# A change to a kernel

A Trainium2 kernel in raw Bass. Each change is traced through the code before it is run; then its result is given, and at the end why.

## The inputs

From the reference program:

~~~python
D_MODEL = 1024
BATCH = 1
SEQ = 256
DEPTH = 1
HEAD_DIM = D_MODEL // 8
DN_HEADS = 4
DN_DK = HEAD_DIM
DN_DV = HEAD_DIM
DN_CONV = 4
DN_CHUNK = 64
FOX_HEADS = 4
FOX_HD = HEAD_DIM
FOX_BLOCK = 128
MOE_EXPERTS = 32
MOE_TOPK = 4
MOE_FF = D_MODEL
MOE_BLOCK = 128
SWIGLU_LIMIT = 7.0
SWIGLU_ALPHA = 1.702
N_MOD = 6
RMS_EPS = 1e-6
L2_EPS = 1e-6
DN_QKV = DN_HEADS * (2 * DN_DK + DN_DV)
DN_W = DN_HEADS * DN_DV
FOX_W = FOX_HEADS * FOX_HD
IN_SIZES = (DN_QKV, DN_W, DN_HEADS, DN_HEADS, 3 * FOX_W, FOX_HEADS, D_MODEL, D_MODEL)
N_IN = sum(IN_SIZES)
kernel_name = "hybrid_deltanet_fox_moe_adaln"
_drawn_inputs = setup_inputs
def setup_inputs(seed: int = 0) -> dict:
    key = jax.random.key(seed)
    ks = jax.random.split(key, 24)
    f32 = jnp.float32
    nrm = jax.random.normal
    x = nrm(ks[0], (BATCH, SEQ, D_MODEL), f32)
    c = nrm(ks[1], (BATCH, D_MODEL), f32)
    w_ada = nrm(ks[2], (DEPTH, D_MODEL, N_MOD * D_MODEL), f32) * (0.5 * D_MODEL ** -0.5)
    b_ada = 0.02 * nrm(ks[3], (DEPTH, N_MOD * D_MODEL), f32)
    g_norm1 = 1.0 + 0.02 * nrm(ks[4], (DEPTH, D_MODEL), f32)
    w_in = nrm(ks[5], (DEPTH, D_MODEL, N_IN), f32) * D_MODEL ** -0.5
    conv_w = nrm(ks[6], (DEPTH, DN_CONV, DN_QKV), f32) * DN_CONV ** -0.5
    a_log = jnp.log(jax.random.uniform(ks[7], (DEPTH, DN_HEADS), f32, 1.0, 16.0))
    dt = jnp.exp(jax.random.uniform(ks[8], (DEPTH, DN_HEADS), f32, math.log(1e-3), math.log(1e-1)))
    dt_bias = jnp.log(jnp.expm1(dt))
    g_onorm = 1.0 + 0.02 * nrm(ks[9], (DEPTH, DN_DV), f32)
    b_fgate = jax.random.uniform(ks[10], (DEPTH, FOX_HEADS), f32, 1.0, 4.0)
    w_o_delta = nrm(ks[11], (DEPTH, DN_W, D_MODEL), f32) * DN_W ** -0.5
    w_o_fox = nrm(ks[12], (DEPTH, FOX_W, D_MODEL), f32) * FOX_W ** -0.5
    w_out = nrm(ks[13], (DEPTH, D_MODEL, D_MODEL), f32) * D_MODEL ** -0.5
    g_norm2 = 1.0 + 0.02 * nrm(ks[14], (DEPTH, D_MODEL), f32)
    w_router = nrm(ks[15], (DEPTH, D_MODEL, MOE_EXPERTS), f32) * D_MODEL ** -0.5
    b_router = 0.01 * nrm(ks[16], (DEPTH, MOE_EXPERTS), f32)
    w_gate_up = nrm(ks[17], (DEPTH, MOE_EXPERTS, D_MODEL, 2 * MOE_FF), f32) * D_MODEL ** -0.5
    b_gate_up = 0.01 * nrm(ks[18], (DEPTH, MOE_EXPERTS, 2 * MOE_FF), f32)
    w_down = nrm(ks[19], (DEPTH, MOE_EXPERTS, MOE_FF, D_MODEL), f32) * MOE_FF ** -0.5
    b_down = 0.01 * nrm(ks[20], (DEPTH, MOE_EXPERTS, D_MODEL), f32)
    g_final = 1.0 + 0.02 * nrm(ks[21], (D_MODEL,), f32)
    return {"x": x, "c": c, "w_ada": w_ada, "b_ada": b_ada, "g_norm1": g_norm1, "w_in": w_in,
            "conv_w": conv_w, "a_log": a_log, "dt_bias": dt_bias, "g_onorm": g_onorm, "b_fgate": b_fgate,
            "w_o_delta": w_o_delta, "w_o_fox": w_o_fox, "w_out": w_out, "g_norm2": g_norm2,
            "w_router": w_router, "b_router": b_router, "w_gate_up": w_gate_up, "b_gate_up": b_gate_up,
            "w_down": w_down, "b_down": b_down, "g_final": g_final}
def setup_inputs(seed=0):
    import zlib
    import numpy as np
    out = dict(_drawn_inputs(seed))
    spreads = {}
    factors = {'g_norm1': 2.874,
     'g_onorm': 4.882,
     'b_gate_up': 55.644,
     'b_down': 64.0,
     'g_final': 7.412,
     'g_norm2': 6.842,
     'b_router': 7.585}
    for name, (base, spread) in spreads.items():
        noise = np.random.default_rng([zlib.crc32(name.encode()), seed]).standard_normal(out[name].shape)
        drawn = base * np.exp(spread * noise) if base else spread * noise
        out[name] = __import__('jax').numpy.asarray(drawn.astype(out[name].dtype))
    for name, factor in factors.items():
        out[name] = (out[name] * factor).astype(out[name].dtype)
    return out
~~~

## The kernel

This version passes the check below. Parts that the changes do not touch are left out, as marked.

~~~python
from contextlib import ExitStack
import concourse.bass as bass
from concourse import mybir
F32 = mybir.dt.float32
U32 = mybir.dt.uint32
F32R = mybir.dt.float32r
ALU = mybir.AluOpType
ACT = mybir.ActivationFunctionType
AX = mybir.AxisListType
P = 128
BIG = 1e30
def mask_columns():
    kept = [("ident", P), ("iota_slot", 64), ("iota_expert", 32), ("rms_eps", 1), ("ones", P), ("before", P),
            ("bias_row", 64), ("fold", 32)]
    early = [("cum_chunk", P), ("suffix_chunk", P), ("cum_all_ones", 2 * P),
             ("outside_strict", P), ("outside_incl_t", P), ("fox_open", P), ("fox_outside", P)]
# ... lines 17 to 19 left out
        at, d = 0, {}
# ... lines 21 to 25 left out
def layer_kernel(nc, x, c, w_ada, b_ada, g_norm1, w_in, conv_w, a_log, dt_bias, g_onorm, b_fgate,
                 w_o_delta, w_o_fox, w_out, g_norm2, w_router, b_router, w_gate_up, b_gate_up,
                 w_down, b_down, g_final, kept_masks, early_masks, out):
    T, D = x.shape[1], x.shape[2]
    KD = D // P
    TT = T // P
    HD = g_onorm.shape[1]
    H = a_log.shape[1]
    CH = 64
    NCH = T // CH
    E = w_router.shape[2]
# ... lines 37 to 44 left out
    UNIT = 2048
    NSTREAM = 8
    LEVELS = 6
# ... lines 48 to 54 left out
    (KEPT, NKEPT), (EARLY, NEARLY) = mask_columns()
    with ExitStack() as ctx:
# ... lines 57 to 59 left out
        kept_at = -(-nc.sbuf_base // 32) * 32
# ... lines 61 to 65 left out
        ps = ctx.enter_context(nc.psum_tensor("ps", [P, 8, 512], F32))
        def rounded(name, at, n):
            return nc.alloc_sbuf_tensor_at(name, [P, n], F32R, offset=at)[:, :]
        sems = {}
        def S(name):
            if name not in sems:
                sems[name] = ctx.enter_context(nc.semaphore(name))
            return sems[name]
        flat = ring[:, :, :].rearrange("p u n -> p (u n)")
        def arena(at, n):
            return flat[:, NSTREAM * UNIT + at:NSTREAM * UNIT + at + n]
        def keep(at, n):
            return kept[:, at:at + n]
# ... lines 79 to 85 stand in the diff
        up_a = keep(7680, 512)
        sig_a = act_t = keep(8192, 512)
# ... lines 88 to 94 left out
        mod = keep(o + 128, 48)
# ... lines 96 to 101 left out
        xg = keep(o + 2793, 1024).rearrange("p (k c) -> p k c", k=KD)
        assert o + 2793 + 1024 <= PERSIST
# ... lines 104 to 115 stand in the diff
        mod_rows = keep(8704, 512)
        small_t = keep(9216, 256)
# ... lines 118 to 144 stand in the diff
        w_t = dec_a
        state = Lm[:, 0]
# ... lines 147 to 154 stand in the diff
        def em(name, w=None):
# ... lines 156 to 163 left out
        s12 = sm(24).rearrange("p (t c) -> p t c", t=TT)
        alog_b, dt_b, fg_b = sm(4), sm(4), sm(4)
        beta = sm(8).rearrange("p (t h) -> p t h", t=TT)
        y8, ab8, e8, u8, l8, g8 = [sm(16).rearrange("p (t h) -> p t h", t=TT) for _ in range(6)]
        ea = sm(4)
        cums = sm(48).rearrange("p (a t h) -> p a t h", a=3, t=TT)
        bx = sm(8).rearrange("p (t h) -> p t h", t=TT)
        kdf = sm(8).rearrange("p (t h) -> p t h", t=TT)
        eg = sm(16).rearrange("p (h n) -> p h n", h=H)
# ... lines 173 to 198 left out
        def vec(name, i=0, n=1):
            return vecs[:, BCVEC[name] + i:BCVEC[name] + i + n]
# ... lines 201 to 207 left out
        def wait_past_first(eng, sem, count):
            if not (isinstance(count, int) and count == 0):
                eng.wait_ge(sem, count)
        def bank(b, a=0, n=512):
            return ps[:, b, a:a + n]
        win3 = w_in[0].rearrange("(k p) n -> p k n", p=P)
        def ada_unit(part, k):
# ... lines 215 to 222 stand in the diff
            return [(name, u, win_unit(col + 256 * u)) for u in us]
        UNITS = ada_part(0) + win_part("dn", 0, range(6))
        UNITS += ada_part(1, (0, 1)) + win_part("fqk", COL_FOX, (0, 1, 2)) + ada_part(1, (2, 3, 4))
        UNITS += win_part("fqk", COL_FOX, (3,)) + ada_part(1, (5,)) + win_part("fv", COL_FOX + 2 * W, (0, 1))
# ... lines 227 to 236 stand in the diff
        SUMMED_NAMES = [f"ada{part}" for part in SUMMED]
        USED_AT = {}
# ... lines 239 to 243 left out
        WHOLE = 1
# ... lines 245 to 256 stand in the diff
        def unit_r(n):
            return lo_slots[n % NSTREAM]
        def unit_arrived(pe, name, i):
            n = UNIT_AT[(name, i)]
            pe.wait_ge(S(f"slot_in{n % NSTREAM}"), 16 * (n // NSTREAM + 1))
            return unit_sb(n)
# ... lines 263 to 267 left out
        def _(sp):
# ... lines 269 to 300 left out
            def load_gu(e, par, v, k0=0, kk=4, refill=False):
                s0 = par * KD + 4 * v + k0
                sp.dma_start(flat[:, s0 * UNIT:(s0 + kk) * UNIT].rearrange("p (k n) -> p k n", k=kk),
                             gu_rows(e, v)[:, k0:k0 + kk, :]).then_inc(
                    expert_chunk_sem(s0 if kk == 2 and not refill else par * KD + 4 * v), 16)
            def dn_rows(e, j):
                return w_down[0, e, j * 4 * P:(j + 1) * 4 * P, :].rearrange("(p k) n -> p (k n)", k=4)
            def load_dn(e, par, j):
                if j == 1:
                    sp.dma_start(flat[:, 18 * UNIT:20 * UNIT], dn_rows(e, 1)).then_inc(S("dn_high_in"), 16)
                elif par == 0:
# ... lines 312 to 329 stand in the diff
            sp.wait_ge(S("ya_ps"), 4)
            load_gu(0, 0, 0, 0, 2)
            load_gu(1, 1, 1, 0, 2)
            sp.wait_ge(S("merged_ready"), 4)
            load_gu(1, 1, 0, 0, 2)
            sp.wait_ge(S("out_ps"), 2)
# ... lines 336 to 341 stand in the diff
            def next_gu(I, i, par, vs=range(2)):
# ... lines 343 to 416 left out
        def _(pe):
            def mm(dst, lhsT, rhs, start, stop):
                return pe.matmul(dst, lhsT, rhs, start=start, stop=stop, skip_group_check=True)
# ... lines 420 to 519 left out
            def project(name, u, ms=(0, 1)):
                n = nproj[0]
                b = n % 2
                if (name, u) in SPLIT:
                    last = project_split(name, u, ms)
                    if ms[-1] == 1:
                        last.then_inc(S("unit_used"), 1)
# ... lines 527 to 531 left out
                for m in ms:
# ... lines 533 to 539 stand in the diff
                    nproj[0] += 1
# ... lines 541 to 551 left out
            last.then_inc(S("small_ps"), 1)
# ... lines 553 to 566 stand in the diff
            last.then_inc(S("cums_ps"), 1)
# ... lines 568 to 587 left out
            for t in range(TT):
                for h in range(H):
# ... lines 590 to 596 stand in the diff
            last.then_inc(S("tok_ps"), 1)
# ... lines 598 to 662 left out
            last.then_inc(S("fox_ps"), 1)
# ... lines 664 to 684 stand in the diff
                            2: lambda: fox_branch(0), 3: lambda: ada_over_rows(2, 6)}
            for n in range(NCH):
# ... lines 687 to 705 left out
                elif n % 2:
                    cols = rows if n == 1 else slice(0, P)
# ... lines 708 to 711 left out
                if n == 2:
                    pe.wait_ge(S("obT_ready"), 1)
                between_vnew[n]()
            pe.wait_ge(S("yb_taken"), 1)
# ... lines 716 to 735 stand in the diff
# ... lines 736 to 743 left out
            def raw_logits(half):
# ... lines 745 to 747 left out
                if half == 1:
# ... lines 749 to 762 stand in the diff
# ... lines 763 to 769 left out
            pe.wait_ge(S("gt2b_ready"), 1)
# ... lines 771 to 927 left out
        def _(act):
# ... lines 929 to 948 left out
            link(A(rstd, bank(5, 0, T), ACT.Ln, scale=1.0 / D, bias=km("rms_eps")))
# ... lines 950 to 960 stand in the diff
                    else:
                        act.wait_ge(S("unit_used"), USED_AT[SPLIT[prev]])
                A(hi_buf_r(n)[:, :, cols], w[:, :, cols], ACT.Copy).then_inc(S("split_hi"), 1)
# ... lines 964 to 976 left out
            def take(name, u):
                n = nproj[0]
                nproj[0] += 1
                ahead = n - WHOLE + 2
                if 2 <= ahead < BEFORE_GATES:
                    split_hi(ahead, 0)
                    split_hi(ahead, 1)
                if name == "dn":
                    return
                act.wait_ge(S("unit_used"), USED_AT[(name, u)])
                src = bank(n % 2).rearrange("p (m n) -> p m n", m=2)
                f = {"z": ACT.Silu, "gates": ACT.Sigmoid}.get(name, ACT.Copy)
                if name == "fv":
                    dst = fv[:, :, 256 * u:256 * u + 256]
                else:
                    dst = {"fqk": fqk, "z": zT, "gates": gates}[name][:, 2 * u:2 * u + 2, :]
                A(dst, src, f).then_inc(S("proj_taken"), 1)
# ... lines 994 to 999 left out
            A(small_t[0:12, :], ps[0:12, 2, 0:T], ACT.Copy).then_inc(S("small_t_ready"), 1)
# ... lines 1001 to 1017 stand in the diff
                    S("qk_sq_ready"), 1)
# ... lines 1019 to 1025 stand in the diff
                last = A(tmp[:, i * 512:(i + 1) * 512], bank(b), ACT.Ln, bias=km("rms_eps"))
            last.then_inc(S("qk_ss_taken"), 1)
            act.wait_ge(S("qk_ss_taken"), 1)
            for half in range(2):
                dst = tmp[:, half * 1024:(half + 1) * 1024]
                A(dst, dst, ACT.Exp, scale=-0.5).then_inc(S("qk_rstd"), 1)
            take("fv", 0)
# ... lines 1033 to 1042 stand in the diff
                split_hi(n, 0)
                split_hi(n, 1)
            take("gates", 0)
            for s in range(1, LEVELS):
# ... lines 1047 to 1054 stand in the diff
                        for h in range(H):
# ... lines 1056 to 1058 left out
                if s == 4:
                    act.wait_ge(S("fox_ps"), 3)
                    A(fox_pt0[:, 0:2, :], ps[:, 2, :].rearrange("p (h n) -> p h n", h=2), ACT.Copy)
                    A(fox_pt0[:, 2:4, :], ps[:, 7, :].rearrange("p (h n) -> p h n", h=2), ACT.Copy).then_inc(
                        S("fox_pt_ready"), 1)
                if s == 5:
# ... lines 1065 to 1086 stand in the diff
                    last = A(u_sb[:, t, h, :], bank(3 + t, h * P, P), ACT.Square,
                             accum_out=oss[:, t, h:h + 1])
# ... lines 1089 to 1095 stand in the diff
                dst = h2tok[:, t, 512 * b:512 * b + 512].rearrange("s (k p) -> s p k", k=4)
                return A(dst, runs_of(bank(2 * t + b)), ACT.Copy)
            for b in range(2):
# ... lines 1099 to 1101 left out
                for t in range(TT):
# ... lines 1103 to 1119 stand in the diff
            for t in range(TT):
# ... lines 1121 to 1173 left out
        def _(dve):
# ... lines 1175 to 1249 left out
            add_rows(1, 3)
# ... lines 1251 to 1278 stand in the diff
            dve.wait_ge(S("cums_taken"), 1)
# ... lines 1280 to 1290 left out
            for half in range(2):
# ... lines 1292 to 1294 left out
                if half == 0:
                    STT(v, v, SCALE, r, ALU.mult, ALU.mult).then_inc(S("unit_qk"), 1)
                else:
                    TTn(v, v, r, ALU.mult).then_inc(S("unit_qk"), 1)
            dve.wait_ge(S("unit_qk"), 2)
            dve.wait_ge(S("cums_ps"), 2)
            for t in range(TT):
                for h in range(H):
                    row = bank(3 + h // 2, (h % 2) * T + t * P, P)
                    STT(dec_l[:, t, h, :], row, cums[:, 0, t, h:h + 1], em("outside_strict"), ALU.subtract, ALU.add)
# ... lines 1305 to 1313 stand in the diff
                           ALU.mult)
# ... lines 1315 to 1320 left out
            for t in range(TT):
                last = per_head(vb[:, t], 3 + t, beta[:, t, :])
# ... lines 1323 to 1329 stand in the diff
                               ALU.mult, ALU.mult)
# ... lines 1331 to 1395 left out
            for n in range(NCH):
                t, r = n // 2, (n % 2) * CH
                rows = slice(r, r + CH)
                if n > 0:
                    dve.wait_ge(S("ws_ps"), n)
                    TTn(vnew[rows, t], u_sb[rows, t], ps[rows, 2, :].rearrange("p (h n) -> p h n", h=H),
                        ALU.subtract).then_inc(S("vnew_ready"), 1)
                if n < 2:
                    add_rows(2, 4 + 2 * n)
                if n < NCH - 1:
# ... lines 1406 to 1408 left out
                    else:
                        for h in range(H):
# ... lines 1411 to 1416 stand in the diff
                        take_yb(0)
# ... lines 1418 to 1427 left out
            link(STT(A2, mod[:, 32:40], 1.0, vec("g2", 0, KD), ALU.add, ALU.mult))
# ... lines 1429 to 1453 stand in the diff
                dve.wait_ge(S("out_ps"), g + 1)
                for m in (2 * g, 2 * g + 1):
                    STT(xT[:, m, :], bank((5, 6, 7, 4)[g], (m % 2) * T, T), mod[:, 16 + m:17 + m],
                        xT[:, m, :], ALU.mult, ALU.add).then_inc(S("x1_ready"), 1)
                if g == 2:
                    dve.wait_ge(S("ss_half"), 1)
                    TS(x1_eps, x1_ss[:, :, 0], 1.0 / D, EPS, ALU.mult, ALU.add).then_inc(S("x1_eps_ready"), 1)
# ... lines 1461 to 1593 left out
            def normed(t, d):
                cols = slice(512 * d, 512 * d + 512)
# ... lines 1596 to 1601 left out
                normed(0, t)
# ... lines 1603 to 1618 stand in the diff
            for half in range(2):
                hi, lo = slice(64 * half, 64 * half + E), slice(64 * half + E, 64 * half + 2 * E)
# ... lines 1621 to 1626 stand in the diff
# ... lines 1627 to 1634 left out
    same = (r // 64) == (q // 64)
# ... lines 1636 to 1649 left out
        for name, (at, w) in d.items():
# ... lines 1651 to 1671 left out
~~~

## The check

Each version is built for the chip and then run in the instruction-level simulator with its race detector on. The run must end, and the outputs must be finite and agree with the reference within bounds. A version can fail by a data race, a semaphore race, a deadlock, NaN or inf, wrong values, a read of memory that it has not written, or a refusal by the build. The simulator fills memory that was never written with NaN and refuses most reads of bytes that still belong to an earlier tile. The race detector takes semaphore waits and drains, with what follows from them, as order. Queue order serves between TensorE's matmuls and transposes, except in the row-tile case below; on another engine it does not order a compute instruction's write after an earlier compute instruction's read, whatever the distance. It also counts as data races, when nothing orders them, two engines on one PSUM bank and 32-partition quadrant, reads included; two matmuls from different row tiles of one tiling mode into one bank and quadrant; and two Pool instructions in which different Q7 cores both read or both write the same 16 partitions, the cores being counted from each operand's start partition. A wait on an engine's compute instruction covers its earlier compute instructions. Most reads of SBUF or PSUM bytes last written under another tensor's name are refused, padding included.

## Change 1, to the kernel above

~~~diff
--- before.py
+++ after.py
@@ -79,7 +79,7 @@
         def arena_r(name, at, n):
             return rounded(name, ring_at + 4 * (NSTREAM * UNIT + at), n)
         h2tok = keep(0, 2048).rearrange("p (t d) -> p t d", t=TT)
-        bias_raw = keep(2048, 1024).rearrange("p (b n) -> p b n", b=2)
+        bias_raw = keep(0, 1024).rearrange("p (b n) -> p b n", b=2)
         dn_kept = keep(2048, 2 * UNIT)
         ypair = keep(6144, 1024)
         gate_a = keep(7168, 512)
@@ -104,12 +104,12 @@
         act_t_last = keep(o + 2281, 512)
         xtok = keep(0, 2048).rearrange("p (t d) -> p t d", t=TT)
         xT = keep(6144, 2048).rearrange("p (k n) -> p k n", k=KD)
-        hT = keep(4096, 2048).rearrange("p (k n) -> p k n", k=KD)
         hT_hi_r = rounded("hT_hi", kept_at + 4 * 4096, 2048).rearrange("p (k n) -> p k n", k=KD)
         hT_lo_r = rounded("hT_lo", kept_at + 4 * 2048, 2048).rearrange("p (k n) -> p k n", k=KD)
         hT_first = keep(0, 2048).rearrange("p (k n) -> p k n", k=KD)
-        bias_hi_r = rounded("bias_hi", kept_at + 4 * 3072, 1024).rearrange("p (b n) -> p b n", b=2)
-        merged = keep(4096, 2048).rearrange("p (k n) -> p k n", k=KD)
+        bias_hi_r = rounded("bias_hi", kept_at + 4 * 1024, 1024).rearrange("p (b n) -> p b n", b=2)
+        merged_hi_r = rounded("merged_hi", kept_at + 4 * 4096, 2048).rearrange("p (k n) -> p k n", k=KD)
+        merged_lo_r = rounded("merged_lo", kept_at, 2048).rearrange("p (k n) -> p k n", k=KD)
         gt2b = keep(2048, 1024).rearrange("p (k n) -> p k n", k=KD)
         x1sq = keep(3072, 1024).rearrange("p (t n) -> p t n", t=TT)
         run_rows = keep(o + 2793, 512)
@@ -118,27 +118,27 @@
         fox_e0 = keep(0, 512).rearrange("p (h n) -> p h n", h=H)
         fox_e1 = keep(512, 1024).rearrange("p (h n) -> p h n", h=H)
         fox_p0 = keep(1536, 512).rearrange("p (h n) -> p h n", h=H)
-        fox_p1 = arena(10276, 1024).rearrange("p (h n) -> p h n", h=H)
+        fox_p1 = arena(10240, 1024).rearrange("p (h n) -> p h n", h=H)
         fox_pt0 = keep(0, 1024).rearrange("p (h n) -> p h n", h=H)
         fox_pt1 = keep(1024, 512).rearrange("p (h n) -> p h n", h=H)
         gates = arena(0, 4096).rearrange("p (m n) -> p m n", n=T)
         zT = arena(4096, 1024).rearrange("p (m n) -> p m n", n=T)
-        qkv = arena(8228, 3072).rearrange("p (m n) -> p m n", n=T)
+        qkv = arena(8192, 3072).rearrange("p (m n) -> p m n", n=T)
         qn, kn, vT = qkv[:, 0:4, :], qkv[:, 4:8, :], qkv[:, 8:12, :]
-        fqk = arena(11300, 2048).rearrange("p (m n) -> p m n", n=T)
-        fv = arena(13348, 1024).rearrange("p (t n) -> p t n", t=TT)
-        masks_early = arena(14372, NEARLY)
-        gb = arena(16292, 2048).rearrange("p (t h n) -> p t h n", t=TT, h=2 * H)
-        kbx = arena(18340, 1024).rearrange("p (t h n) -> p t h n", t=TT, h=H)
-        vb = arena(19364, 1024).rearrange("p (t h n) -> p t h n", t=TT, h=H)
+        fqk = arena(11264, 2048).rearrange("p (m n) -> p m n", n=T)
+        fv = arena(13312, 1024).rearrange("p (t n) -> p t n", t=TT)
+        masks_early = arena(14336, NEARLY)
+        gb = arena(16384, 2048).rearrange("p (t h n) -> p t h n", t=TT, h=2 * H)
+        kbx = arena(18432, 1024).rearrange("p (t h n) -> p t h n", t=TT, h=H)
+        vb = arena(19456, 1024).rearrange("p (t h n) -> p t h n", t=TT, h=H)
         kd = arena(20480, 1024).rearrange("p (t h n) -> p t h n", t=TT, h=H)
         attn_t = arena(21504, 1024).rearrange("p (t h n) -> p t h n", t=TT, h=H)
         tmp = arena(22528, 2048)
         Lm = arena(5120, 1024).rearrange("p (t h n) -> p t h n", t=TT, h=H)
         Mm = arena(6144, 1024).rearrange("p (t h n) -> p t h n", t=TT, h=H)
         Rm = arena(7168, 1024).rearrange("p (t h n) -> p t h n", t=TT, h=H)
-        Xm = arena(16292, 1024).rearrange("p (t h n) -> p t h n", t=TT, h=H)
-        Um = arena(17316, 1024).rearrange("p (t h n) -> p t h n", t=TT, h=H)
+        Xm = arena(16384, 1024).rearrange("p (t h n) -> p t h n", t=TT, h=H)
+        Um = arena(17408, 1024).rearrange("p (t h n) -> p t h n", t=TT, h=H)
         dec_l = arena(22528, 1024).rearrange("p (t h n) -> p t h n", t=TT, h=H)
         dec_a = arena(23552, 1024).rearrange("p (t h n) -> p t h n", t=TT, h=H)
         u_sb = dec_l
@@ -147,8 +147,10 @@
         vnew = Mm
         o_sb = Rm
         exg = keep(o + 1257, 1024).rearrange("p (h n) -> p h n", h=H)
-        oaT = arena(11264, 1024).rearrange("p (h n) -> p h n", h=H)
-        obT = arena(10240, 1024).rearrange("p (h n) -> p h n", h=H)
+        oaT_hi_r = arena_r("oaT_hi", 9216, 1024).rearrange("p (h n) -> p h n", h=H)
+        oaT_lo_r = arena_r("oaT_lo", 8192, 1024).rearrange("p (h n) -> p h n", h=H)
+        obT_hi_r = arena_r("obT_hi", 10240, 1024).rearrange("p (h n) -> p h n", h=H)
+        obT_lo_r = arena_r("obT_lo", 11264, 1024).rearrange("p (h n) -> p h n", h=H)
         def km(name):
             a, w = KEPT[name]
             return masks_kept[:, a:a + w]
@@ -215,8 +217,9 @@
             return w_ada[0, k * P:(k + 1) * P, part * UNIT:(part + 1) * UNIT], None
         def win_unit(col):
             return win3[:, :, col:col + 256], ("p (k n) -> p k n", dict(k=KD))
-        def rows_unit(w, r0, kk):
-            return (w[0, r0:r0 + kk * P, :].rearrange("(k p) n -> p k n", p=P), ("p (k n) -> p k n", dict(k=kk)))
+        def columns_unit(w, col, n):
+            kk = UNIT // n
+            return (w[0].rearrange("(k p) n -> p k n", p=P)[:, :, col:col + n], ("p (k n) -> p k n", dict(k=kk)))
         def ada_part(part, ks=range(KD)):
             return [(f"ada{part}", k, ada_unit(part, k)) for k in ks]
         def win_part(name, col, us):
@@ -227,10 +230,9 @@
         UNITS += ada_part(1, (6, 7)) + win_part("z", COL_Z, (0, 1))
         UNITS += win_part("gates", COL_GATES, range(5)) + ada_part(2, range(3))
         UNITS += win_part("gates", COL_GATES, range(5, 8)) + ada_part(2, range(3, KD))
-        UNITS += [("wo_fox", u, rows_unit(w_o_fox, 256 * u, 2)) for u in range(2)]
-        UNITS += [("wo_delta", u, rows_unit(w_o_delta, 256 * u, 2)) for u in range(2)]
-        wout3 = w_out[0].rearrange("(k p) n -> p k n", p=P)
-        UNITS += [("w_out", u, (wout3[:, :, 256 * u:256 * u + 256], ("p (k n) -> p k n", dict(k=KD)))) for u in range(4)]
+        UNITS += [("wo_fox", u, columns_unit(w_o_fox, 512 * u, 512)) for u in range(2)]
+        UNITS += [("wo_delta", u, columns_unit(w_o_delta, 512 * u, 512)) for u in range(2)]
+        UNITS += [("w_out", u, columns_unit(w_out, 256 * u, 256)) for u in range(4)]
         NUNITS = len(UNITS)
         UNIT_AT = {(name, i): n for n, (name, i, _) in enumerate(UNITS)}
         SUMMED = (1, 2)
@@ -245,12 +247,21 @@
         SPLIT = [("dn", u) for u in range(WHOLE, 6)] + [("fqk", u) for u in range(4)]
         SPLIT += [("fv", u) for u in range(2)] + [("z", u) for u in range(2)]
         BEFORE_GATES = len(SPLIT)
-        SPLIT += [("gates", u) for u in range(6)]
-        HI_BUF = [n % 2 for n in range(BEFORE_GATES)] + [0, 1, 1, 1, 2, 2]
+        SPLIT += [("gates", u) for u in range(8)]
+        AFTER_GATES = len(SPLIT)
+        SPLIT += [("wo_fox", u) for u in range(2)] + [("wo_delta", u) for u in range(2)]
+        SPLIT += [("w_out", u) for u in range(4)]
+        SPLIT_AT = {unit: n for n, unit in enumerate(SPLIT)}
+        HI_BUF = [n % 2 for n in range(BEFORE_GATES)] + [0, 1, 1, 1, 2, 2, 3, 4] + [3, 4] * 4
         HI_PREV = [max([j for j in range(n) if HI_BUF[j] == b], default=None) for n, b in enumerate(HI_BUF)]
-        hi_bufs = [arena_r(f"w_hi{b}", at, UNIT) for b, at in enumerate((0, UNIT, 22528))]
+        hi_bufs = [arena_r(f"w_hi{b}", at, UNIT) for b, at in enumerate((0, UNIT, 22528, 14336, 12288))]
+        def split_rows(n):
+            return 4 if SPLIT[n][0] in ("wo_fox", "wo_delta") else KD
         def hi_buf_r(n):
-            return hi_bufs[HI_BUF[n]].rearrange("p (k n) -> p k n", k=KD)
+            return hi_bufs[HI_BUF[n]].rearrange("p (k n) -> p k n", k=split_rows(n))
+        def split_half(n, m):
+            w = UNIT // split_rows(n) // 2
+            return slice(m * w, (m + 1) * w)
         def unit_sb(n):
             return ring[:, n % NSTREAM, :]
         lo_slots = [rounded(f"w_lo{k}", ring_at + 4 * UNIT * k, UNIT) for k in range(NSTREAM)]
@@ -312,18 +323,17 @@
                     sp.dma_start(flat[:, 16 * UNIT:18 * UNIT], dn_rows(e, 0)).then_inc(S("dn_even_in"), 16)
                 else:
                     sp.dma_start(dn_kept, dn_rows(e, 0)).then_inc(S("dn_odd_in"), 16)
-            last_before = UNIT_AT[("wo_fox", 0)]
-            for n in range(KD + 6, last_before + 1):
+            first_branch = UNIT_AT[("wo_fox", 0)]
+            for n in range(KD + 6, first_branch + 1):
                 stream(n)
             sp.wait_ge(S("fox_ps"), 5)
             load_dn(0, 0, 0)
-            load_gu(1, 1, 1, 2, 2)
-            for n in range(last_before + 1, NUNITS):
+            for n in range(first_branch + 1, NUNITS):
                 stream(n)
-            assert UNIT_AT[("wo_fox", 0)] % NSTREAM == 6 and NUNITS % NSTREAM == 6
+            assert first_branch % NSTREAM == 6 and NUNITS % NSTREAM == 6
             sp.wait_ge(S("oT_ps"), 1)
             load_dn(0, 0, 1)
-            sp.wait_ge(S("oaT_ready"), 1)
+            sp.wait_ge(S("oaT_ready"), 2)
             load_gu(1, 1, 0, 2, 2)
             sp.wait_ge(S("yb_ps"), 4)
             load_gu(0, 0, 1, 2, 2)
@@ -336,6 +346,7 @@
             load_gu(0, 0, 0, 2, 2)
             sp.wait_ge(S("out_ps"), 4)
             load_gu(0, 0, 1, 0, 2)
+            load_gu(1, 1, 1, 2, 2)
             sp.wait_ge(S("gt2_ps"), 1)
             sp.wait_ge(S("rstd_ready"), 2)
             load_dn(1, 1, 0)
@@ -533,7 +544,7 @@
                     for k in range(KD):
                         if n == 0 and m == 0 and k % 4 == 0:
                             pe.wait_ge(S("hT_low" if k == 0 else "hT_high"), 1)
-                        lhsT, rhs = w[:, k, m * P:(m + 1) * P], (hT_first if n < WHOLE else hT)[:, k, :]
+                        lhsT, rhs = w[:, k, m * P:(m + 1) * P], hT_first[:, k, :]
                         last = mm(bank(b, m * T, T), lhsT, rhs, k == 0, k == KD - 1)
                 if ms[-1] == 1:
                     last.then_inc(S("unit_used"), 1)
@@ -553,14 +564,14 @@
             project("fqk", 1)
             project("fqk", 2)
             pe.wait_ge(S("early_in"), 16)
-            pe.wait_ge(S("g8_ready"), 1)
+            pe.wait_ge(S("decay_steps"), 4)
             for t in range(TT):
                 mm(bank(2, 288 + 8 * t, 8), em("cum_chunk"), g8[:, t, :], True, True)
                 mm(bank(2, 304 + 8 * t, 8), em("suffix_chunk"), g8[:, t, :], True, True)
             mm(bank(2, 320, 8), em("cum_all_ones", P), g8[:, 0, :], True, True)
             mm(bank(2, 328, 8), em("cum_all_ones", P), g8[:, 1, :], True, False)
             mm(bank(2, 328, 8), km("ones"), g8[:, 0, :], False, True).then_inc(S("cums_ps"), 1)
-            pe.wait_ge(S("gb_ready"), 1)
+            pe.wait_ge(S("decay_steps"), 5)
             for h in range(H):
                 for t in range(TT):
                     last = mm(bank(3 + h // 2, (h % 2) * T + t * P, P), gb[:, t, h, :], em("cum_chunk"), True, True)
@@ -590,7 +601,7 @@
                     last = pe.transpose(bank((2, 7)[t], h * P, P), kn[:, h, t * P:(t + 1) * P], ident)
             last.then_inc(S("tok_ps"), 1)
             pe.wait_ge(S("dec_ready"), 1)
-            pe.wait_ge(S("exg_ready"), 1)
+            pe.wait_ge(S("decay_acts"), 4)
             for t in range(TT):
                 for h in range(H):
                     last = pe.transpose(bank(3 + t, h * P, P), vT[:, h, t * P:(t + 1) * P], ident)
@@ -664,21 +675,33 @@
             pe.wait_ge(S("uw_taken"), 1)
             pe.wait_ge(S("uw_taken"), 2)
             pe.wait_ge(S("qd_ready"), 1)
-            pe.wait_ge(S("hT_whole"), 1)
-            def branch_column(w, o, b, m):
-                for k in range(H):
-                    last = mm(bank(b, (m % 2) * T, T), w[k // 2][:, k % 2, m * P:(m + 1) * P], o[:, k, :],
-                              k == 0, k == H - 1)
+            def split_products(dst, name, u, ms, nk, mov_hi, mov_lo, hi_wait, lo_wait, early=()):
+                n = SPLIT_AT[(name, u)]
+                hi = hi_buf_r(n)
+                lo = unit_r(UNIT_AT[(name, u)]).rearrange("p (k n) -> p k n", k=split_rows(n))
+                cols = [slice((m * P) % (UNIT // nk), (m * P) % (UNIT // nk) + P) for m in ms]
+                begun = False
+                for ks in (early, [k for k in range(nk) if k not in early]):
+                    for j, c in enumerate(cols):
+                        pe.wait_ge(S("split_lo"), 2 * n + 1 + c.start // (UNIT // nk // 2))
+                        for k in ks:
+                            hi_wait(k)
+                            for stat in (hi, lo):
+                                last = mm(dst(j), stat[:, k, c], mov_hi[:, k, :], not begun, False)
+                                begun = True
+                lo_wait()
+                for j, c in enumerate(cols):
+                    for k in range(nk):
+                        last = mm(dst(j), hi[:, k, c], mov_lo[:, k, :], False, k == nk - 1)
                 return last
-            def out_branch(w, o, b, g, sem):
-                for m in (2 * g, 2 * g + 1):
-                    last = branch_column(w, o, b, m)
-                last.then_inc(S(sem), 1)
+            def branch_columns(name, b, ms, hi_wait=lambda k: None, lo_wait=lambda: None):
+                o_hi, o_lo = {"wo_fox": (obT_hi_r, obT_lo_r), "wo_delta": (oaT_hi_r, oaT_lo_r)}[name]
+                return split_products(lambda j: bank(b, (ms[j] % 2) * T, T), name, ms[0] // 4, ms, H, o_hi, o_lo,
+                                      hi_wait, lo_wait)
             def fox_branch(g):
-                wf = [unit_arrived(pe, "wo_fox", u).rearrange("p (k n) -> p k n", k=2) for u in range(2)]
                 if g < 2:
                     pe.wait_ge(S("proj_taken"), nproj[0] - 7 + g)
-                out_branch(wf, obT, g % 2, g, "yb_ps")
+                branch_columns("wo_fox", g % 2, (2 * g, 2 * g + 1)).then_inc(S("yb_ps"), 1)
             between_state = {1: lambda: project("gates", LEVELS, (1,)), 2: lambda: project("gates", LEVELS + 1, (1,)),
                              3: lambda: fox_branch(1)}
             between_vnew = {0: lambda: project("gates", LEVELS, (0,)), 1: lambda: project("gates", LEVELS + 1, (0,)),
@@ -716,20 +739,21 @@
             fox_branch(2)
             mod_transposes(2, 6)
             pe.wait_ge(S("yb_taken"), 2)
-            wf = [unit_arrived(pe, "wo_fox", u).rearrange("p (k n) -> p k n", k=2) for u in range(2)]
-            branch_column(wf, obT, 1, 6)
+            branch_columns("wo_fox", 1, (6,))
             pe.wait_ge(S("on_ready"), 1)
             for h in range(H):
                 for t in range(TT):
                     last = pe.transpose(bank((2, 7)[h // 2], (h % 2) * T + t * P, P), o_sb[:, t, h, :], ident)
             last.then_inc(S("oT_ps"), 1)
-            branch_column(wf, obT, 1, 7).then_inc(S("yb_ps"), 1)
-            wd = [unit_arrived(pe, "wo_delta", u).rearrange("p (k n) -> p k n", k=2) for u in range(2)]
-            pe.wait_ge(S("oaT_ready"), 1)
+            branch_columns("wo_fox", 1, (7,)).then_inc(S("yb_ps"), 1)
             for g in range(4):
                 if g >= 2:
                     pe.wait_ge(S("ya_taken"), g - 1)
-                out_branch(wd, oaT, 3 + g % 2, g, "ya_ps")
+                def hi_wait(k):
+                    pe.wait_ge(S("oaT_hi_ready"), k // 2 + 1)
+                def lo_wait():
+                    pe.wait_ge(S("oaT_ready"), 2)
+                branch_columns("wo_delta", 3 + g % 2, (2 * g, 2 * g + 1), hi_wait, lo_wait).then_inc(S("ya_ps"), 1)
                 if g == 1:
                     pe.wait_ge(S("lpart_ready"), 1)
                     mm(bank(2, 0, E), km("ones"), lpart, True, True).then_inc(S("lconst_ps"), 1)
@@ -749,14 +773,13 @@
                     last.then_inc(S("logits_ps"), 1)
             pe.wait_ge(S("mod_cols_taken"), 3)
             for g in range(4):
-                wo = unit_arrived(pe, "w_out", g).rearrange("p (k n) -> p k n", k=KD)
-                for m in (2 * g, 2 * g + 1):
-                    for k in range(KD):
-                        if m == 0 and k % 2 == 0:
-                            pe.wait_ge(S("merged_ready"), k // 2 + 1)
-                        last = mm(bank((5, 6, 7, 4)[g], (m % 2) * T, T), wo[:, k, (m % 2) * P:(m % 2) * P + P],
-                                  merged[:, k, :], k == 0, k == KD - 1)
-                last.then_inc(S("out_ps"), 1)
+                def hi_wait(k):
+                    pe.wait_ge(S("merged_hi_ready"), k // 2 + 1)
+                def lo_wait():
+                    pe.wait_ge(S("merged_ready"), 4)
+                split_products(lambda j: bank((5, 6, 7, 4)[g], j * T, T), "w_out", g, (2 * g, 2 * g + 1), KD,
+                               merged_hi_r, merged_lo_r, hi_wait, lo_wait, range(6) if g == 0 else ()).then_inc(
+                    S("out_ps"), 1)
                 if g > 0:
                     token_sums(g - 1)
                 if g == 2:
@@ -950,11 +973,23 @@
             A(rstd, rstd, ACT.Exp, scale=-0.5).then_inc(S("rstd_ready"), 1)
             def split_hi(n, m):
                 name, u = SPLIT[n]
-                w = unit_arrived(act, name, u).rearrange("p (k n) -> p k n", k=KD)
-                cols = slice(m * P, (m + 1) * P)
+                w = unit_arrived(act, name, u).rearrange("p (k n) -> p k n", k=split_rows(n))
+                cols = split_half(n, m)
                 prev = HI_PREV[n]
-                if HI_BUF[n] == 2 and prev is None:
+                if n >= AFTER_GATES:
+                    before, v = SPLIT[prev]
+                    if before == "gates":
+                        act.wait_ge(S("unit_used"), USED_AT[SPLIT[prev]])
+                    elif before == "w_out":
+                        act.wait_ge(S("out_ps"), v + 1)
+                    else:
+                        act.wait_ge(S({"wo_fox": "yb_ps", "wo_delta": "ya_ps"}[before]), 2 * v + 2)
+                elif HI_BUF[n] == 2 and prev is None:
                     act.wait_ge(S("attn_ready"), 1)
+                elif HI_BUF[n] == 3:
+                    act.wait_ge(S("M_ready"), LEVELS - 1)
+                elif HI_BUF[n] == 4:
+                    act.wait_ge(S("fox_ps"), 5)
                 elif prev is not None:
                     if m == 0 and name != "fv" and SPLIT[prev][0] != "fv":
                         act.wait_ge(S("half_used"), prev + 1)
@@ -1001,17 +1036,17 @@
             for u in range(3):
                 silu_qkv(u)
             take("fqk", 0)
-            act.wait_ge(S("s12_ready"), 1)
-            A(beta, s12[:, :, 0:4], ACT.Sigmoid).then_inc(S("beta_ready"), 1)
+            act.wait_ge(S("decay_steps"), 1)
+            A(beta, s12[:, :, 0:4], ACT.Sigmoid).then_inc(S("decay_acts"), 1)
             for u in range(3, 5):
                 silu_qkv(u)
             link(silu_qkv(5))
-            act.wait_ge(S("y8_ready"), 1)
+            act.wait_ge(S("decay_steps"), 2)
             A(ea, alog_b, ACT.Exp)
-            A(e8, ab8, ACT.Exp, scale=-1.0).then_inc(S("e8_ready"), 1)
+            A(e8, ab8, ACT.Exp, scale=-1.0).then_inc(S("decay_acts"), 1)
             take("fqk", 1)
-            act.wait_ge(S("u8_ready"), 1)
-            A(l8, u8, ACT.Ln).then_inc(S("l8_ready"), 1)
+            act.wait_ge(S("decay_steps"), 3)
+            A(l8, u8, ACT.Ln).then_inc(S("decay_acts"), 1)
             for half in range(2):
                 A(tmp[:, half * 1024:(half + 1) * 1024],
                   qkv[:, 4 * half:4 * half + 4, :].rearrange("p h n -> p (h n)"), ACT.Square).then_inc(
@@ -1019,7 +1054,7 @@
             take("fqk", 2)
             act.wait_ge(S("cums_ps"), 2)
             link(A(exg.rearrange("p (b h) n -> p b (h n)", b=2), ps[:, 3:5, :], ACT.Exp))
-            A(eg, exg[:, :, CH - 1:T:CH], ACT.Copy).then_inc(S("exg_ready"), 1)
+            A(eg, exg[:, :, CH - 1:T:CH], ACT.Copy).then_inc(S("decay_acts"), 1)
             take("fqk", 3)
             act.wait_ge(S("qk_ss_ps"), 2)
             for i, b in enumerate((2, 7, 5, 6)):
@@ -1033,10 +1068,10 @@
             take("fv", 1)
             act.wait_ge(S("cums_taken"), 1)
             link(A(bx, cums[:, 0, :, 0:H], ACT.Exp))
-            A(kdf, cums[:, 1, :, 0:H], ACT.Exp).then_inc(S("bx_ready"), 1)
+            A(kdf, cums[:, 1, :, 0:H], ACT.Exp).then_inc(S("decay_acts"), 1)
             act.wait_ge(S("dec_ready"), 1)
             A(dec_l, dec_l, ACT.Exp, scale=-1.0)
-            A(dec_a, dec_a, ACT.Exp).then_inc(S("decay_ready"), 1)
+            A(dec_a, dec_a, ACT.Exp).then_inc(S("decay_acts"), 1)
             take("z", 0)
             take("z", 1)
             for n in range(BEFORE_GATES, BEFORE_GATES + 2):
@@ -1047,8 +1082,7 @@
                 act.wait_ge(S("R_ps"), s)
                 A(Rm[:, 0], bank(2).rearrange("p (h n) -> p h n", h=H), ACT.Copy)
                 A(Rm[:, 1], bank(7).rearrange("p (h n) -> p h n", h=H), ACT.Copy).then_inc(S("R_ready"), 1)
-                if s < LEVELS - 1:
-                    split_hi(BEFORE_GATES + s + 1, 0)
+                split_hi(BEFORE_GATES + s + 1, 0)
                 if s == 3:
                     act.wait_ge(S("fox_max_ready"), 1)
                     for t in range(TT):
@@ -1065,22 +1099,28 @@
                     act.wait_ge(S("fox_ps"), 4)
                     A(fox_pt1, bank(2).rearrange("p (h n) -> p h n", h=H), ACT.Copy).then_inc(S("fox_pt_ready"), 1)
                 take("gates", s)
-                if s < LEVELS - 1:
-                    split_hi(BEFORE_GATES + s + 1, 1)
+                split_hi(BEFORE_GATES + s + 1, 1)
             act.wait_ge(S("uw_ps"), 1)
             A(u_sb[CH:P, 0], ps[CH:P, 2, :].rearrange("p (h n) -> p h n", h=H), ACT.Copy)
             A(u_sb[:, 1], bank(7).rearrange("p (h n) -> p h n", h=H), ACT.Copy).then_inc(S("uw_taken"), 1)
             act.wait_ge(S("uw_ps"), 2)
             A(w_t, ps[:, 3:5, :].rearrange("p t (h n) -> p t h n", h=H), ACT.Copy).then_inc(S("uw_taken"), 1)
             act.wait_ge(S("fox_ps"), 5)
-            A(obT, ps[:, 5:7, :].rearrange("p b (h n) -> p (b h) n", h=2), ACT.Copy).then_inc(S("obT_ready"), 1)
-            take("gates", LEVELS)
-            take("gates", LEVELS + 1)
-            act.wait_ge(S("hT_whole"), 1)
+            A(obT_hi_r, ps[:, 5:7, :].rearrange("p b (h n) -> p (b h) n", h=2), ACT.Copy).then_inc(
+                S("obT_hi_ready"), 1)
+            def split_unit(name, u):
+                for m in range(2):
+                    split_hi(SPLIT_AT[(name, u)], m)
+            split_unit("gates", LEVELS + 1)
             for q in range(4):
                 act.dma_start(bias_raw[E * q:E * q + E, :, :],
                               b_gate_up[0].rearrange("e (b h n) -> e h b n", b=2, h=2)[:, q // 2]).then_inc(
                     S("bias_in"), 16)
+            take("gates", LEVELS)
+            split_unit("wo_fox", 0)
+            take("gates", LEVELS + 1)
+            split_unit("wo_fox", 1)
+            split_unit("wo_delta", 0)
             for t in range(TT):
                 act.wait_ge(S("o_ps"), t + 1)
                 for h in range(H):
@@ -1089,7 +1129,22 @@
             link(last)
             A(oss, oss, ACT.Sqrt, scale=1.0 / HD, bias=km("rms_eps")).then_inc(S("oss_ready"), 1)
             A(ssum[:, 0:1], km("rms_eps"), ACT.Sqrt)
-            act.wait_ge(S("bias_split"), 5)
+            split_hi(SPLIT_AT[("wo_delta", 1)], 0)
+            for j in range(2):
+                act.wait_ge(S("oaT_raw"), j + 1)
+                A(oaT_hi_r[:, 2 * j:2 * j + 2, :], zT[:, 2 * j:2 * j + 2, :], ACT.Copy).then_inc(S("oaT_hi_ready"), 1)
+            split_hi(SPLIT_AT[("wo_delta", 1)], 1)
+            def take_merged(g):
+                ms = slice(2 * g, 2 * g + 2)
+                act.wait_ge(S("merged_raw"), g + 1)
+                A(merged_hi_r[:, ms, :], gates[:, ms, :], ACT.Copy).then_inc(S("merged_hi_ready"), 1)
+            take_merged(0)
+            take_merged(1)
+            split_unit("w_out", 0)
+            take_merged(2)
+            take_merged(3)
+            for u in range(1, 4):
+                split_unit("w_out", u)
             def runs_of(a):
                 return a.rearrange("s (p k) -> s p k", k=4)
             def take_h2tok(t, b):
@@ -1103,17 +1158,15 @@
                     last = A(x1sq[:, t, :], bank(2 * t + b), ACT.Square, accum_out=x1_ss[:, t, b:b + 1])
                 if b == 0:
                     last.then_inc(S("ss_half"), 1)
-                    for t in range(TT):
-                        last = take_h2tok(t, 0)
-                    last.then_inc(S("h2tok_taken"), 1)
             link(last)
             act.wait_ge(S("x1_eps_ready"), 1)
             for t in range(TT):
                 last = A(x1_rstd[:, t:t + 1], x1_ss[:, t, 1:2], ACT.Sqrt, scale=1.0 / D, bias=x1_eps[:, t:t + 1])
             last.then_inc(S("rstd_ready"), 1)
-            for t in range(TT):
-                last = take_h2tok(t, 1)
-            last.then_inc(S("h2tok_taken"), 1)
+            for b in range(2):
+                for t in range(TT):
+                    last = take_h2tok(t, b)
+                last.then_inc(S("h2tok_taken"), 1)
             act.wait_ge(S("gt2_ps"), 1)
             A(gt2_row.rearrange("p (b n) -> p b n", b=2), ps[:, 6:8, :], ACT.Copy).then_inc(S("gt2_taken"), 1)
             act.wait_ge(S("top_ready"), 1)
@@ -1251,28 +1304,28 @@
             dve.wait_ge(S("conv_ready"), 6)
             dve.wait_ge(S("small_ps"), 2)
             ins = CP(s12, bank(2, 256, 24).rearrange("p (t c) -> p t c", t=TT))
-            ins.then_inc(S("s12_ready"), 1)
-            dve.wait_ge(S("s12_ready"), 1)
+            ins.then_inc(S("decay_steps"), 1)
+            dve.wait_ge(S("decay_steps"), 1)
             dve.wait_ge(S("narrow_in"), 80)
             TTn(y8[:, :, 0:4], s12[:, :, 4:8], dt_b.unsqueeze(1).to_broadcast([P, TT, H]), ALU.add)
             link(STT(y8[:, :, 4:8], s12[:, :, 8:12], -1.0, fg_b.unsqueeze(1).to_broadcast([P, TT, H]),
                      ALU.mult, ALU.subtract))
-            STT(ab8, y8, -1.0, y8, ALU.mult, ALU.max).then_inc(S("y8_ready"), 1)
-            dve.wait_ge(S("e8_ready"), 1)
+            STT(ab8, y8, -1.0, y8, ALU.mult, ALU.max).then_inc(S("decay_steps"), 1)
+            dve.wait_ge(S("decay_acts"), 2)
             ins = TS(u8, e8, 1.0, None, ALU.add)
-            ins.then_inc(S("u8_ready"), 1)
-            dve.wait_ge(S("u8_ready"), 1)
+            ins.then_inc(S("decay_steps"), 1)
+            dve.wait_ge(S("decay_steps"), 3)
             link(STT(ab8, u8, 1.0, e8, ALU.subtract, ALU.subtract))
             link(dve.reciprocal(g8, u8))
             link(TTn(g8, g8, ab8, ALU.mult))
             link(STT(y8, y8, 0.0, g8, ALU.max, ALU.subtract))
-            dve.wait_ge(S("l8_ready"), 1)
+            dve.wait_ge(S("decay_acts"), 3)
             link(TTn(y8, y8, l8, ALU.add))
             STT(g8[:, :, 0:4], y8[:, :, 0:4], -1.0, ea.unsqueeze(1).to_broadcast([P, TT, H]), ALU.mult, ALU.mult)
             ins = TS(g8[:, :, 4:8], y8[:, :, 4:8], -1.0, None, ALU.mult)
-            ins.then_inc(S("g8_ready"), 1)
-            dve.wait_ge(S("g8_ready"), 1)
-            CP(gb, g8.unsqueeze(3).to_broadcast([P, TT, 2 * H, P])).then_inc(S("gb_ready"), 1)
+            ins.then_inc(S("decay_steps"), 1)
+            dve.wait_ge(S("decay_steps"), 4)
+            CP(gb, g8.unsqueeze(3).to_broadcast([P, TT, 2 * H, P])).then_inc(S("decay_steps"), 1)
             dve.wait_ge(S("cums_ps"), 1)
             ins = CP(cums.rearrange("p a t h -> p (a t h)"), bank(2, 288, 48))
             ins.then_inc(S("cums_taken"), 1)
@@ -1305,9 +1358,9 @@
                     last = STT(dec_a[:, t, h, :], row, cums[:, 0, t, h:h + 1], em("outside_incl_t"),
                                ALU.subtract, ALU.subtract)
             last.then_inc(S("dec_ready"), 1)
-            dve.wait_ge(S("exg_ready"), 1)
-            dve.wait_ge(S("bx_ready"), 1)
-            dve.wait_ge(S("beta_ready"), 1)
+            dve.wait_ge(S("decay_acts"), 4)
+            dve.wait_ge(S("decay_acts"), 5)
+            dve.wait_ge(S("decay_acts"), 1)
             link(TTn(bx, bx, beta, ALU.mult))
             def per_head(dst, b, f):
                 return TTn(dst, bank(b).rearrange("p (h n) -> p h n", h=H), f.unsqueeze(2).to_broadcast([P, H, P]),
@@ -1323,7 +1376,7 @@
             last.then_inc(S("tok_taken"), 1)
             take_mod_rows(1, 5)
             dve.wait_ge(S("pairs_ps"), 1)
-            dve.wait_ge(S("decay_ready"), 1)
+            dve.wait_ge(S("decay_acts"), 6)
             for t in range(TT):
                 for h in range(H):
                     last = STT(Lm[:, t, h, :], bank((2, 7)[t], h * P, P), beta[:, t, h:h + 1], dec_l[:, t, h, :],
@@ -1411,6 +1464,10 @@
                             last = STT(state[:, h, :], state[:, h, :], eg[:, h, n:n + 1], bank(7, h * P, P),
                                        ALU.mult, ALU.add)
                     last.then_inc(S("state_ready"), 1)
+                    if n == 0:
+                        dve.wait_ge(S("obT_hi_ready"), 1)
+                        TTn(obT_lo_r, ps[:, 5:7, :].rearrange("p b (h n) -> p (b h) n", h=2),
+                            obT_hi_r.bitcast(F32), ALU.subtract).then_inc(S("obT_ready"), 1)
                     if n < 2:
                         add_rows(2, 5 + 2 * n)
                     else:
@@ -1429,25 +1486,32 @@
             take_yb(2)
             dve.wait_ge(S("oT_ps"), 1)
             for j, b in enumerate((2, 7)):
-                last = STT(oaT[:, 2 * j:2 * j + 2, :], bank(b).rearrange("p (h n) -> p h n", h=2), vec("go"),
-                           zT[:, 2 * j:2 * j + 2, :], ALU.mult, ALU.mult)
-            last.then_inc(S("oaT_ready"), 1)
+                STT(zT[:, 2 * j:2 * j + 2, :], bank(b).rearrange("p (h n) -> p h n", h=2), vec("go"),
+                    zT[:, 2 * j:2 * j + 2, :], ALU.mult, ALU.mult).then_inc(S("oaT_raw"), 1)
+            for j in range(2):
+                hs = slice(2 * j, 2 * j + 2)
+                dve.wait_ge(S("oaT_hi_ready"), j + 1)
+                TTn(oaT_lo_r[:, hs, :], zT[:, hs, :], oaT_hi_r[:, hs, :].bitcast(F32), ALU.subtract).then_inc(
+                    S("oaT_ready"), 1)
             take_yb(3)
             TTn(wrout, wrout, A2.unsqueeze(2).to_broadcast([P, KD, E]), ALU.mult)
             link(TTn(wrout_runs, wrout_runs, B2_runs.unsqueeze(2).to_broadcast([P, KD, E]), ALU.mult))
             dve.tensor_reduce(lpart, wrout_runs.rearrange("p k e -> p e k"), AX.X, ALU.add).then_inc(
                 S("lpart_ready"), 1)
+            CP(gt2b, mod[:, 40:48].unsqueeze(2).to_broadcast([P, KD, P])).then_inc(S("gt2b_ready"), 1)
             dve.wait_ge(S("bias_split"), 5)
-            CP(gt2b, mod[:, 40:48].unsqueeze(2).to_broadcast([P, KD, P])).then_inc(S("gt2b_ready"), 1)
             for g in range(4):
                 ms = slice(2 * g, 2 * g + 2)
                 dve.wait_ge(S("ya_ps"), g + 1)
-                TTn(merged[:, ms, :], bank(3 + g % 2).rearrange("p (m n) -> p m n", m=2), gates[:, ms, :],
+                TTn(gates[:, ms, :], bank(3 + g % 2).rearrange("p (m n) -> p m n", m=2), gates[:, ms, :],
                     ALU.mult).then_inc(S("ya_taken"), 1)
                 dve.wait_ge(S("yb_taken"), g + 1)
                 dve.wait_ge(S("ya_taken"), g + 1)
-                TTn(merged[:, ms, :], merged[:, ms, :], gates[:, 8 + 2 * g:10 + 2 * g, :], ALU.add).then_inc(
-                    S("merged_ready"), 1)
+                TTn(gates[:, ms, :], gates[:, ms, :], gates[:, 8 + 2 * g:10 + 2 * g, :], ALU.add).then_inc(
+                    S("merged_raw"), 1)
+                dve.wait_ge(S("merged_hi_ready"), g + 1)
+                TTn(merged_lo_r[:, ms, :], gates[:, ms, :], merged_hi_r[:, ms, :].bitcast(F32),
+                    ALU.subtract).then_inc(S("merged_ready"), 1)
             dve.wait_ge(S("lconst_ps"), 1)
             TTn(lconst, bank(2, 0, E), brout, ALU.add)
             for g in range(4):
@@ -1603,16 +1667,17 @@
             normed(1, 1)
         @block.gpsimd
         def _(pool):
-            for n, (name, u) in enumerate(SPLIT):
-                lo = unit_sb(UNIT_AT[(name, u)]).rearrange("p (k n) -> p k n", k=KD)
-                lo_r = unit_r(UNIT_AT[(name, u)]).rearrange("p (k n) -> p k n", k=KD)
+            def split_lo(n):
+                name, u = SPLIT[n]
+                lo = unit_sb(UNIT_AT[(name, u)]).rearrange("p (k n) -> p k n", k=split_rows(n))
+                lo_r = unit_r(UNIT_AT[(name, u)]).rearrange("p (k n) -> p k n", k=split_rows(n))
                 for m in range(2):
-                    cols = slice(m * P, (m + 1) * P)
+                    cols = split_half(n, m)
                     pool.wait_ge(S("split_hi"), 2 * n + m + 1)
                     pool.tensor_tensor(lo_r[:, :, cols], lo[:, :, cols], hi_buf_r(n)[:, :, cols].bitcast(F32),
                                        ALU.subtract).then_inc(S("split_lo"), 1)
-            pool.wait_ge(S("unit_used"), USED_AT[SPLIT[-1]])
-            pool.tensor_tensor(hT, hT_hi_r.bitcast(F32), hT_lo_r.bitcast(F32), ALU.add).then_inc(S("hT_whole"), 1)
+            for n in range(SPLIT_AT[("wo_delta", 0)]):
+                split_lo(n)
             pool.wait_ge(S("bias_in"), 64)
             pool.tensor_copy(bias_hi_r, bias_raw).then_inc(S("bias_split"), 1)
             pool.wait_ge(S("bias_split"), 1)
@@ -1621,6 +1686,8 @@
                 pool.tensor_copy(bias_r[hi], bias_raw[hi]).then_inc(S("bias_split"), 1)
                 pool.tensor_tensor(bias_r[lo], bias_raw[lo], bias_hi_r[lo].bitcast(F32), ALU.subtract).then_inc(
                     S("bias_split"), 1)
+            for n in range(SPLIT_AT[("wo_delta", 0)], len(SPLIT)):
+                split_lo(n)
             pool.wait_ge(S("logits_ps"), 1)
             pool.memset(ypair, 0.0).then_inc(S("zeroed"), 1)
             pool.wait_ge(S("zeroed"), 1)
~~~

### Trace

1. Hunks in order.
- `bias_raw` moves to kept 0..1024; `hT` goes; `bias_hi_r` to kept 1024..2048; `merged_hi_r` at kept 4096, `merged_lo_r` at kept 0..2048.
- Arena shifts: `qkv` 8192, `fox_p1` 10240, `fqk` 11264, `fv` 13312, `masks_early` 14336, `gb`/`Xm` 16384, `Um` 17408, `kbx` 18432, `vb` 19456.
- New float32r names: `oaT_hi` 9216, `oaT_lo` 8192, `obT_hi` 10240, `obT_lo` 11264.
- `columns_unit`; `SPLIT` grows to 29 entries; hi buffers 3 (arena 14336..16384) and 4 (arena 12288..14336).
- SP: `load_gu(1, 1, 1, 2, 2)` moves after `out_ps` 4; `oaT_ready` wait becomes 2.
- PE: `hT_first`; `decay_steps`/`decay_acts` replace eleven semaphores; `split_products` for three weights; `hT_whole` wait gone.
- ACT: new `split_hi` waits, copies into `obT_hi_r`, `oaT_hi_r`, `merged_hi_r`; bias DMA earlier; `bias_split` wait gone; `take_h2tok` moved.
- DVE: lo subtracts; in-place work on `zT` and `gates`; `gt2b` copy before `bias_split`.
- Pool: `split_lo` in two runs around the bias block.

2. Merged counters. `decay_steps` is raised only by DVE: s12=1, ab8=2, u8=3, g8=4, gb=5; ACT waits 1, 2, 3, PE 4, 5, all matching. `decay_acts` is raised only by ACT: beta=1, e8=2, l8=3, eg=4, kdf=5, dec_a=6; DVE waits 2, 3, 4, 5, 1, 6 and PE 4. One incrementing engine each, so every count names one instruction.

3. Indices. `BEFORE_GATES`=13, gates 13..20, `AFTER_GATES`=21, wo_fox 21, 22, wo_delta 23, 24, w_out 25..28. `HI_BUF`: 19→3, 20→4, then 3, 4 alternating; `HI_PREV` is n−2 from 21 on. ACT issues splits in order 19, 20, 21, 22, 23, 24, 25..28, so `split_hi` counts match Pool's `2 * n + m + 1`. For wo_fox g=1, cols start 256, 384, wait 2·21+2=44, the second half. For w_out, starts 0, 128, half width 128: 2n+1, 2n+2. Counts agree.

4. Buffer 3 first write (n=19, at s=5) covers `masks_early`. The wait is `M_ready` 5; the mask readers' relation to `M_ready` is in left-out lines. Buffer 4 covers the fk half of `fqk` and `fv`; `fox_ps` 5 is the last fox increment visible, so PE's reads lie before it. `obT_hi` over `fox_p1` also follows `fox_ps` 5.

5. Does the early bias DMA into kept 0..1024 hit `fox_pt0`? It is issued after ACT's `fox_ps` 5 wait, and ACT's own writes to `fox_pt0` were read by PE before that count. `bias_hi_r` over `fox_pt1`/`fox_p0` follows `bias_in` 64, hence that same wait. `merged_lo_r` over both bias buffers follows DVE's `bias_split` 5. Closed by those three waits.

6. `gt2b` (kept 2048..3072) overlies `hT_lo`, last read by gates 7 on PE. DVE passed `oT_ps` 1, a later PE instruction, which covers it. `merged_hi_r` over `hT_hi`: ACT waits `merged_raw`, after `ya_ps`. Ordered.

7. PSUM flags. In `split_products` only the first matmul has start=True. The Trainium skill (PSUM — Partial Sum Buffer) states that `first_mm` clears the bank's bits, not data, and a later matmul overwrites where bits are clear. So j=1's first matmul overwrites columns 256..512, the rest add. `branch_columns(..., 1, (7,))` clears bits but keeps column 6's finished data. For g=0 with `early=range(6)`, k=6, 7 accumulate onto set bits. Values hold.

8. Banks 5, 6 hold obT. DVE's new read waits `obT_hi_ready`, so it does not overlap ACT's copy. But this read now comes at n=0 of the chunk loop, later than the old ACT read. PE waits `obT_ready` only at n==2. Bank 6 is written by `ada_over_rows(2, 6)` at n=3; the banks of the o matmuls (`cols = rows if n == 1`, lines 687–711) are not printed. ACT squares o from `bank(3 + t)`, which points to banks 3, 4. PE's n=1 step depends on `state_ready` 1, raised just before the subtract, not after it. The old code had the same single wait at n==2 for ACT's read, and `mod_transposes(2, 6)` lies past it; no printed line writes 5 or 6 earlier.

9. Deadlock, ACT against PE in the chunk loop. ACT: split 20 (needs `fox_ps` 5), take gates 6, split 21 (`unit_used` of gates 6, PE n=1), take gates 7 (PE n=2 state), split 22, split 23 (`yb_ps` 2, `fox_branch(1)` at n=3). `fox_branch(0)` needs `split_lo` 43, 44 from split 21 and a `proj_taken` count; `fox_branch(1)` needs take gates 7, which precedes split 23. Then ACT waits `o_ps`; the t=1 increment comes inside the loop. No cycle, subject to SP's unprinted `stream` waits.

10. Stream slots: wo_fox0 in slot 6, wo_fox1 slot 7, wo_delta 0, 1, w_out 2..5, which replace ada2 units. `fox_branch(2)` follows the loop and `ada_over_rows(2, 6)`. wo_delta0 (slot 0) replaces the unit eight earlier, gates 6 or an ada2 unit: order gates5, 6, 7, ada2 3..7, fox0; fox0−8 = gates 5, fox1 → gates 6, delta0 → gates 7, delta1 → ada2 3. All are released before use.

11. Split 24 m=0 waits `yb_ps` 4. PE raises it after `oT_ps`, which needs `on_ready` from DVE, which needs `oss_ready`; ACT raised that before. Column 7 needs `split_lo` 46, done. ACT then waits `oaT_raw`, from DVE after `oT_ps`. PE ya g=0 needs `split_lo` 47, 48; Pool reaches them after the bias block, needing only `bias_in`. ya g=2 needs 49, 50 and `ya_taken` 1; DVE needs `bias_split` 5 and `ya_ps` 1. Clear.

12. Merge loop. DVE g=0: raw 1, waits `merged_hi_ready` 1; ACT `take_merged(0)` follows split 24. `take_merged(1)` needs `ya_ps` 2. `split_unit("w_out", 0)`: prev wo_delta 0, `ya_ps` 2. `take_merged(2)`, (3), then split 26 waits `ya_ps` 4, split 27 `out_ps` 1, split 28 `out_ps` 2. Between, PE runs `token_sums(0)` after g=1 and possibly ACT-dependent work; the ACT squares, whose waits are left out, come after split 28, which waits for `out_ps` 2, raised before `token_sums(0)`. DVE waits `ss_half` at g=2 after `out_ps` 3. No cycle in view.

13. SP overwrites. Arena unit index is 8 + at/2048. `load_dn(0,0,0)` writes units 16, 17 = arena 16384..20480 (`Xm`, `Um`, `kbx`, `vb`) after `fox_ps` 5; previously the same range held `gb`, `kbx`, `vb`; uw matmul order is unprinted. `load_gu(1,1,0,2,2)`: units 10, 11 = arena 4096..8192, includes `zT`; `oaT_ready` 2 follows DVE's read and ACT's copies. `load_gu(0,0,1,2,2)`: slots 6, 7 after `yb_ps` 4. `load_gu(1,1,1,0,2)`: units 12, 13 = 8192..12288 (oaT, obT) after `ya_ps` 4. `load_gu(1,1,0,0,2)`: `gates` after `merged_ready` 4. `load_gu(1,1,1,2,2)`: buffers 4, 3 after `out_ps` 4. All closed.

14. Moved load: s0=14, semaphore `expert_chunk_sem(14)`, unchanged count. `oaT_lo`/`oaT_hi` overlie `qn`/`kn`, written after `oT_ps`. `take_h2tok` over `merged_lo` now follows the squares of both halves; the b=1 wait is unprinted but presumably reaches `out_ps` 4. `x1sq` (kept 3072) lost ACT's `bias_split` wait, yet no bias buffer lives there now.

15. Weighing. No printed fault was found. The riskiest new accesses are DVE's late read of banks 5–6, closed by PE's `obT_ready` wait at n==2, and buffer 3 over `masks_early`, guarded by `M_ready`. A race in unprinted lines remains the likeliest failure; the forecast is a pass.

Verdict before the run: it passes the check (chance of passing: 62 in 100).

### Result

The version failed with a data race.

~~~text
RaceCondition: Serialization hazard (Pool instruction with Q7 core 0 reading SBUF partitions 32-47 then Pool instruction with Q7 core 2 reading SBUF partitions 32-47): the earlier instruction is Pool instruction #54 and engine Pool is only synchronized with Pool instructions through #52 when the current instruction issues; two Q7 cores both reading, or both writing, the same 16 SBUF partitions at the same time can corrupt data and hang the Pool engine (seen on trn2 hardware). Make the Pool engine wait for the earlier instruction's completion before it issues the current one.
Earlier instruction:
I-5984 :  PL TensorTensor out=[dt.float32r@bias_r_set+32768:[[1024, 32], [1, 1024]]] in=[dt.float32@kept_set+443712:[[13866, 32], [1, 1024]], dt.float32@bias_hi_51_set+32768:[[1024, 32], [1, 1024]]] op=AluOpType.subtract  update:S[bias_split]++1
Current instruction:
I-5988 :  PL TensorTensor wait:S[split_hi]>=47 out=[dt.float32r@w_lo0_65_set:[[2048, 128], [512, 4], [1, 256]]] in=[dt.float32@ring_set:[[40960, 128], [512, 4], [1, 256]], dt.float32@w_hi3_63_set:[[2048, 128], [512, 4], [1, 256]]] op=AluOpType.subtract  update:S[split_lo]++1
~~~

## Trying a fix

The message pairs two Pool reads of partitions 32-47. Earlier, `I-5984`, #54: the `bias_r[lo]` subtract of the first half. Its operands start at partition 32, so core 0 has 32-47. Current, `I-5988`: the `split_lo` subtract over 128 partitions, where core 2 has 32-47. Its `split_hi` wait of 47 is 2*23+1, so n=23, wo_delta 0, m=0. Pool's last wait on itself, `bias_split` 1, covers the whole-width copy, fitting #52. Nothing covers the four half-block instructions, because an ACT count does not depend on them. The change set this off by placing `for n in range(SPLIT_AT[("wo_delta", 0)], len(SPLIT)):` right after the bias block. Pool must complete all 1+4 bias instructions, including the half starting at 96, before the loop: `bias_split` 5, once. The first loop is already followed by a whole-width copy and the wait for 1.

~~~diff
--- before.py
+++ after.py
@@ -1687,4 +1687,5 @@
                 pool.tensor_tensor(bias_r[lo], bias_raw[lo], bias_hi_r[lo].bitcast(F32), ALU.subtract).then_inc(
                     S("bias_split"), 1)
+            pool.wait_ge(S("bias_split"), 5)
             for n in range(SPLIT_AT[("wo_delta", 0)], len(SPLIT)):
                 split_lo(n)
~~~

The wait for 5 covers both `bias_r[lo]` subtracts and both copies, so no shifted-core access remains when the whole-width splits issue. All five increments come from earlier Pool instructions, and DVE already waits for the same count, so neither a deadlock nor a wrong count is expected. No memory moves. The remaining risk is a second fault hidden by this one, in the reused banks, buffers or unprinted stream waits; a pass is still more likely. Chance of passing: 78 in 100.

The patched version passed the check.

The pass confirms that the missing Pool wait was the only fault this check still found in these lines; the patched version was not run on a chip. The wait for 5 cures the fault and gives up only overlap between the bias instructions and the first `wo_delta` split. One slip: "the half starting at 96" is loose, as that half starts at 64 and its `bias_r[lo]` subtract at 96.

## Why change 1 failed

The deciding rule comes from the check and the message: the Q7 cores are counted from each operand's start partition, so two cores reading the same 16 partitions race even on different tensors.

In the kernel before the change, `pool.wait_ge(S("logits_ps"), 1)` came next after the bias block, likely ordered behind DVE's `bias_split` 5 wait through `merged_ready`.

On a chip. This kernel was not run on one; the message reports corruption and hangs on trn2, and the Trainium skill (GPSIMD Engine Reference) agrees that consecutive Pool instructions are no barrier.

The trace in hindsight. No step compared Pool's neighbouring instructions. Step 1 noted "Pool: `split_lo` in two runs around the bias block"; step 11 looked there only for deadlock: "Pool reaches them after the bias block, needing only `bias_in`". The printed `hi, lo = slice(64 * half, 64 * half + E), ...` gives the start partitions, the next instruction starts at 0, and the check states the Q7 rule. Step 15's "No printed fault was found" therefore missed one, and its "race in unprinted lines" looked in the wrong place: both instructions and the missing wait are in printed lines.

Recount: `fox_branch(0)` needs only `split_lo` 43, not "43, 44" (step 9); ya g=0 needs 47 and g=2 needs 49, not "47, 48" and "49, 50" (step 11), since starts 0 and 128 lie in the first 256-column half. The two accesses that step 15 called riskiest, banks 5–6 and buffer 3, stand unchanged in the patched version, which passed.

To carry over. When Pool instructions are moved next to other Pool instructions, compare the start partitions of their operands. Where different Q7 cores would both read, or both write, the same 16 partitions, the later instruction must be ordered after the earlier one's completion, by a wait on its count, by one that follows from it or by an explicit drain, even with no data shared.
